# A change to a kernel

A Trainium2 kernel in Tile. Each change is traced through the code before it is run; then its result is given, and at the end why.

## The inputs

From the reference program:

~~~python
D_MODEL = 1024
BATCH = 1
SEQ = 256
DEPTH = 2
GRID_W = 64
CTX_LEN = 256
EPS = 1e-6
ROPE_BASE = 10000.0
Q_BLOCK = 128
MLA_HEADS = 8
MLA_Q_RANK = 256
MLA_KV_RANK = 256
MLA_NOPE = 64
MLA_ROPE = 32
MLA_V = 64
MLA_SCALE = (MLA_NOPE + MLA_ROPE) ** -0.5
DIFF_HEADS = 4
DIFF_DH = 64
SWA_HEADS = 8
SWA_KV_HEADS = 2
SWA_DH = 64
WINDOW = 128
SWA_BLOCK = WINDOW
D_FF = -(-8 * D_MODEL // (3 * 256)) * 256
N_BRANCH = 3
BRANCH_A = MLA_HEADS * MLA_V
BRANCH_B = DIFF_HEADS * 2 * DIFF_DH
BRANCH_C = SWA_HEADS * SWA_DH
KV_SPLITS = (MLA_KV_RANK, MLA_ROPE, 2 * DIFF_HEADS * DIFF_DH, DIFF_HEADS * 2 * DIFF_DH,
             SWA_KV_HEADS * SWA_DH, SWA_KV_HEADS * SWA_DH)
Q_SPLITS = (MLA_Q_RANK, 2 * DIFF_HEADS * DIFF_DH, SWA_HEADS * SWA_DH, N_BRANCH * D_MODEL)
KV_WIDTH = sum(KV_SPLITS)
IN_WIDTH = KV_WIDTH + sum(Q_SPLITS)
kernel_name = 'hybrid_mla_diff_swa_prefix_dit'
_drawn_inputs = setup_inputs
def setup_inputs(seed: int = 0) -> dict:
    key = jax.random.key(seed)
    ks = iter(jax.random.split(key, 32))
    L, D = DEPTH, D_MODEL
    def nrm(shape, std=1.0):
        return jax.random.normal(next(ks), shape, jnp.float32) * std
    def w(shape, fan_in, gain=1.0):
        return nrm(shape, gain * fan_in ** -0.5)
    def gain_vec(shape):
        return 1.0 + nrm(shape, 0.05)
    return {
        'x': nrm((BATCH, SEQ, D)),
        'c': nrm((BATCH, D)),
        'ctx': nrm((BATCH, CTX_LEN, D)),
        'c_ctx': nrm((D,)),
        'w_ada': w((L, D, 6 * D), D, 0.5),
        'b_ada': nrm((L, 6 * D), 0.05),
        'attn_pre_norm': gain_vec((L, D)),
        'attn_post_norm': gain_vec((L, D)),
        'ffn_pre_norm': gain_vec((L, D)),
        'ffn_post_norm': gain_vec((L, D)),
        'w_in': w((L, D, IN_WIDTH), D),
        'mla_q_norm': gain_vec((L, MLA_Q_RANK)),
        'w_uq': w((L, MLA_Q_RANK, MLA_HEADS * (MLA_NOPE + MLA_ROPE)), MLA_Q_RANK),
        'mla_kv_norm': gain_vec((L, MLA_KV_RANK)),
        'w_ukv': w((L, MLA_KV_RANK, MLA_HEADS * (MLA_NOPE + MLA_V)), MLA_KV_RANK),
        'diff_lambda': nrm((L, 4, DIFF_DH), 0.1),
        'diff_norm': gain_vec((L, 2 * DIFF_DH)),
        'swa_sink': nrm((L, SWA_HEADS), 0.5),
        'w_branch_a': w((L, BRANCH_A, D), BRANCH_A),
        'w_branch_b': w((L, BRANCH_B, D), BRANCH_B),
        'w_branch_c': w((L, BRANCH_C, D), BRANCH_C),
        'w_o': w((L, D, D), D),
        'w_gate_up': w((L, D, 2 * D_FF), D),
        'w_down': w((L, D_FF, D), D_FF),
    }
def setup_inputs(seed=0):
    import zlib
    import numpy as np
    out = dict(_drawn_inputs(seed))
    spreads = {}
    factors = {'ffn_post_norm': 2.788,
     'mla_q_norm': 8.0,
     'mla_kv_norm': 7.331,
     'diff_lambda': 6.965,
     'swa_sink': 200.0,
     'diff_norm': 8.0,
     'w_branch_c': 3.836}
    for name, (base, spread) in spreads.items():
        noise = np.random.default_rng([zlib.crc32(name.encode()), seed]).standard_normal(out[name].shape)
        drawn = base * np.exp(spread * noise) if base else spread * noise
        out[name] = jnp.asarray(drawn.astype(out[name].dtype))
    for name, factor in factors.items():
        out[name] = (out[name] * factor).astype(out[name].dtype)
    return out
~~~

## The kernel

This version passes the check below. Parts that the changes do not touch are left out, as marked.

~~~python
import math
from contextlib import ExitStack
import numpy as np
import concourse.bass as bass
import concourse.tile as tile
from concourse import mybir
from concourse._compat import with_exitstack
F32 = mybir.dt.float32
F32R = mybir.dt.float32r
BF16 = mybir.dt.bfloat16
AF = mybir.ActivationFunctionType
ALU = mybir.AluOpType
# ... lines 13 to 15 left out
P = 128
D = 1024
KD = D // P
# ... lines 19 to 27 left out
O_CKV, O_KR, O_DK, O_DV, O_SK, O_SV = 0, 256, 288, 800, 1312, 1440
# ... lines 29 to 67 left out
def trunk(ctx: ExitStack, tc: tile.TileContext, x, c, cx, c_ctx, w_ada, b_ada, attn_pre, attn_post,
          ffn_pre, ffn_post, w_in, q_norm, w_uq, kv_norm, w_ukv, diff_lambda, diff_norm, swa_sink,
          w_ba, w_bb, w_bc, w_o, w_gu, w_dn, const_a, const_b, out):
    nc = tc.nc
    cp = ctx.enter_context(tc.tile_pool(name="cp", bufs=1))
    wp = ctx.enter_context(tc.tile_pool(name="wp", bufs=2))
    bp = ctx.enter_context(tc.tile_pool(name="bp", bufs=1))
    sp = ctx.enter_context(tc.tile_pool(name="sp", bufs=2))
# ... lines 76 to 82 stand in the diff
        return bp.tile(shape, dt, tag="s8", bufs=11, name=name)
    def small(shape, name, bufs=3, dt=F32):
        return sp.tile(shape, dt, tag=name, bufs=bufs, name=name)
    def work():
        return sp.tile([P, 512], F32, tag="w2", bufs=7, name="work")
    ca = cp.tile([P, CA], F32, name="ca")
    nc.sync.dma_start(ca, const_a)
    ident, sel_f = ca[:, 0:128], ca[:, 128:130]
    vc = work()[:16, :P]
    nc.scalar.dma_start(vc[0:8], c.rearrange("o (t p) -> (o t) p", p=P))
    nc.scalar.dma_start(vc[8:16], c_ctx.rearrange("(t p) -> t p", p=P))
    vr = work()[:64, :P]
    nc.vector.memset(vr, 0.0)
    VAP, VFP, VQ, VKV, VDN = 0, 16, 32, 36, 40
    br = work()[:96, :P]
    nc.scalar.dma_start(br, b_ada.rearrange("l (t p) -> (l t) p", p=P))
# ... lines 99 to 107 left out
    def split_into(hi, lo, src, scale=None):
        if scale is None:
            nc.scalar.copy(hi, src)
# ... lines 111 to 116 left out
    def W(src, k, n, scale=None, keep=False, pieces=None, regroup=None):
        return {"src": pieces or [src], "k": k, "n": n, "scale": scale, "keep": keep, "regroup": regroup}
    def add(blocks, compute, tag=""):
        u = Unit(blocks, compute, tag)
        units.append(u)
        for b in blocks:
            b["unit"] = u
            flat.append(b)
    def do_load(b):
        r = wp.tile([P, 1024], F32, tag="raw", bufs=NRAW, name="raw")
# ... lines 127 to 132 left out
    def do_split(b):
# ... lines 134 to 136 left out
        else:
            hl = wp.tile([P, 2, 1024], F32R, tag="hl", bufs=NHL, name="hl")
        b["parts"] = [hl[:, i, :k * n].rearrange("p (k n) -> p k n", k=k) for i in range(2)]
        raw = b.pop("raw")
# ... lines 141 to 146 left out
        for o, c0, c1 in ((0, 0, m), (g * m, m, e)):
            hi, lo = (w[:, :, o:o + g * (c1 - c0)].rearrange("p k (g e) -> p k g e", g=g) for w in b["parts"])
            split_into(hi, lo, rv[:, :, :, c0:c1])
# ... lines 150 to 186 left out
    def flush():
        if fill["D"] is not None:
            for _ in fill["D"]:
                pass
        fill.update(D=None, acc=0.0)
    def start_fill(gen, rate):
        flush()
        fill.update(D=gen, n=rate, acc=0.0)
    def drive(n, side=None, ratio=1.0, at=()):
        acc, t, at = 0.0, 0.0, list(at)
        for _ in range(n):
            for cost in run_unit():
                fillers(cost)
                acc += cost * ratio
# ... lines 201 to 203 left out
                while side is not None and acc > 0:
# ... lines 205 to 207 left out
                    else:
                        acc -= v
        for _, f in at:
            f()
        if side is not None:
            for _ in side:
                pass
    def mm3(ps, a, b, asl, bsl, ks, first=True, last=True):
        for i, k in enumerate(ks):
            st, en = first and i == 0, last and i == len(ks) - 1
            nc.tensor.matmul(ps, lhsT=asl(a[0], k), rhs=bsl(b[0], k), start=st, stop=False)
            nc.tensor.matmul(ps, lhsT=asl(a[0], k), rhs=bsl(b[1], k), start=False, stop=False)
            nc.tensor.matmul(ps, lhsT=asl(a[1], k), rhs=bsl(b[0], k), start=False, stop=en)
            n = 1
            for s in ps.shape[1:]:
                n *= s
            yield 3 * n / 2400
    def now(gen):
        for _ in gen:
            pass
    def full(w, k):
        return w[:, k, :]
    def tok(t):
        return lambda w, k: w[:, k, t * P:(t + 1) * P]
    def cols(a, b):
        return lambda w, k: w[:, k, a:b]
    def rsqrt(ss, n, eps_n):
        r = small([P, n], f"rs{n}")
        nc.gpsimd.tensor_scalar(r, ss, eps_n, None, ALU.add)
        o = small([P, n], f"rq{n}")
        nc.gpsimd.tensor_tensor(o, r, mhalf[:, :n], ALU.pow)
        return o
    def sumsq(src, ss):
        j = work().bitcast(BF16)[:, :src.shape[-1]]
# ... lines 242 to 244 left out
    ps_ = bank("V")
# ... lines 246 to 249 left out
    def vectors():
        ps_ = bank("V")
# ... lines 252 to 257 left out
    def mod_finish(l, kind, q, m, pv):
        ns = pv.shape[-1]
        o = l * 48 + kind * 8 + 2 * q
        b = bt[:, o:o + 2].rearrange("p (f o) -> p f o", o=1).to_broadcast([P, 2, ns])
        mq = m[:, 2 * q:2 * q + 2, :ns]
        nc.vector.tensor_tensor(mq, pv, b, ALU.add)
        if kind in (1, 4):
            off = (VAP if kind == 1 else VFP) + 8 * l + 2 * q
            w = vt[:, off:off + 2].rearrange("p (f o) -> p f o", o=1).to_broadcast([P, 2, ns])
            nc.vector.scalar_tensor_tensor(mq, mq, 1.0, w, ALU.add, ALU.mult)
    def mod_tile(kind):
        return cp.tile([P, KD, 2], F32, tag=f"mod{kind}", name=f"mod{kind}")
    def ada_dve(l, kind, ns):
        gate = kind in (2, 5)
        m = bp.tile([P, 2, D], F32, tag="gw", bufs=1, name="gw") if gate else mod_tile(kind)
        mods[l, kind] = m
        src = w_ada[l]
        def raw(q, h):
            w = sp.tile([P, 4, 256], F32, tag="xt", bufs=2, name="aw")
            c0 = kind * D + q * 256
            nc.sync.dma_start(w, src[h * 512:(h + 1) * 512, c0:c0 + 256].rearrange("(k p) n -> p k n", p=P))
            return w
        nxt = raw(0, 0)
        for q in range(4):
            acc = sp.tile([P, 2, 256], F32, tag="acc", bufs=1, name="acc")
            if gate:
                bw = sp.tile([P, 2, 256], F32, tag="bw", bufs=1, name="bw")
                post = attn_post if kind == 2 else ffn_post
                c0 = kind * D + q * 256
                nc.sync.dma_start(bw[:, 0], b_ada[l:l + 1, c0:c0 + 256].to_broadcast([P, 256]))
                nc.sync.dma_start(bw[:, 1], post[l:l + 1, q * 256:(q + 1) * 256].to_broadcast([P, 256]))
            for h in range(2):
                w = nxt
                if (q, h) != (3, 1):
                    nxt = raw(q + h, 1 - h)
                for k in range(4):
                    for s in range(ns):
                        sc = siluc[:, s, 4 * h + k:4 * h + k + 1]
                        if h == 0 and k == 0:
                            nc.vector.tensor_scalar(acc[:, s], w[:, k], sc, None, ALU.mult)
                        else:
                            nc.vector.scalar_tensor_tensor(acc[:, s], w[:, k], sc, acc[:, s], ALU.mult, ALU.add)
                    yield 0.34 * ns
            yield 1.0
            yield 1.0
            ps = bank("T")
            if gate:
                for s in range(ns):
                    nc.tensor.matmul(ps[:, s * 256:(s + 1) * 256], lhsT=ones, rhs=acc[:, s], start=True, stop=True)
                pv = ps[:, :256 * ns].rearrange("p (s n) -> p s n", s=ns)
                mq = m[:, :ns, q * 256:(q + 1) * 256]
                nc.vector.tensor_tensor(mq, pv, bw[:, 0:1].to_broadcast([P, ns, 256]), ALU.add)
                for s in range(ns):
                    nc.vector.scalar_tensor_tensor(mq[:, s], mq[:, s], 32.0, bw[:, 1], ALU.mult, ALU.mult)
            else:
                n = 64 * ns
                for f in range(2):
                    for s in range(ns):
                        j = 32 * (f * ns + s)
                        nc.tensor.matmul(ps[j:j + 32, :P], lhsT=ones[:, :32], rhs=acc[:, s, f * P:(f + 1) * P], start=True, stop=True)
                sums = small([P, P], "sums", bufs=1)
                nc.scalar.copy(sums[:n], ps[:n, :P])
                yield 0.5
                ps = bank("T")
                nc.tensor.transpose(ps[:, :n], sums[:n], ident[:n, :n])
                mod_finish(l, kind, q, m, ps[:, :n].rearrange("p (f s z) -> p f s z", s=ns, z=32)[:, :, :, 0])
            yield 0.3
    def chain(*gens):
        for g in gens:
            yield from g
    cur = {}
    for t in range(4):
        src = cx if t < 2 else x
        cur[t] = src[0, (t % 2) * P:(t % 2 + 1) * P, :]
    def hT_tiles():
        return [bp.tile([P, KD, 512], F32R, tag="hT", bufs=2, name="hT") for _ in range(2)]
    def load_x(t):
        xt = sp.tile([P, D], F32, tag="xt", bufs=2, name="xt")
        nc.sync.dma_start(xt, cur[t])
        return xt
    def normed(xt):
        ss = small([P, 2], "ssn", bufs=4)
        for b in range(2):
            sumsq(xt[:, b * 512:(b + 1) * 512], ss[:, b:b + 1])
        sm = small([P, 1], "smn")
        nc.gpsimd.tensor_scalar(sm, ss[:, 0:1], ss[:, 1:2], D * EPS, ALU.add, ALU.add)
        r = small([P, 1], "rn")
        nc.gpsimd.tensor_tensor(r, sm, mhalf[:, :1], ALU.pow)
        xn = [work(), work()]
# ... lines 347 to 349 left out
    def transposed(xn, tag="T"):
        ps = bank(tag)
# ... lines 352 to 354 left out
    def modulate_T(xn, t, hT, col, ms, mb):
        s = 1 if t < 2 else 0
        for b in range(2):
            pv = transposed(xn[b], "TS"[b])
            f = work().rearrange("p (k n) -> p k n", k=4)
            ks = slice(4 * b, 4 * b + 4)
            for k in range(4):
                m, a = ms[:, 4 * b + k, s:s + 1], mb[:, 4 * b + k, s:s + 1]
                if b == 0:
                    nc.vector.tensor_scalar(f[:, k], pv[:, k], m, a, ALU.mult, ALU.add)
                else:
                    nc.scalar.activation(f[:, k], pv[:, k], AF.Identity, scale=m, bias=a)
            hi, lo = (w[:, ks, col:col + P] for w in hT)
            nc.scalar.copy(hi, f)
            (nc.gpsimd if b else nc.vector).tensor_tensor(lo, f, hi.bitcast(F32), ALU.subtract)
            yield 0.43
    def residual_early(y0):
        ss = small([P, 2], "ssy", bufs=5)
        sumsq(y0, ss[:, 0:1])
        return ss, y0
    def residual(t, early, y1, gw, xt):
        ss, y0 = early
        sumsq(y1, ss[:, 1:2])
        yg = [work(), work()]
        for h, y in enumerate((y0, y1)):
            nc.vector.tensor_tensor(yg[h], y, gw[:, 1 if t < 2 else 0, h * 512:(h + 1) * 512], ALU.mult)
        sm = small([P, 1], "smy")
        nc.gpsimd.tensor_scalar(sm, ss[:, 0:1], ss[:, 1:2], D * EPS, ALU.add, ALU.add)
        r = small([P, 1], "ry")
        nc.gpsimd.tensor_tensor(r, sm, mhalf[:, :1], ALU.pow)
        for h, g in enumerate(yg):
            hs = slice(h * 512, (h + 1) * 512)
            nc.vector.scalar_tensor_tensor(xt[:, hs], g, r, xt[:, hs], ALU.mult, ALU.add)
    xts = [sp.tile([P, D], F32, tag="xt", bufs=2, name="xt") for _ in range(2)] + [s8([P, D], F32, "xs") for _ in range(2)]
    zT = [s8([P, 4, 512], F32, "zT") for _ in range(2)]
    aws = {}
    def ada_load(kind, q):
        w = s8([P, 2, 4, 256], F32, "aw")
        for h in range(2):
            nc.sync.dma_start(w[:, h], w_ada[0, h * 512:(h + 1) * 512, kind * D + q * 256:kind * D + (q + 1) * 256]
                              .rearrange("(k p) n -> p k n", p=P))
        aws[kind, q] = w
# ... lines 397 to 404 left out
    hT = hT_tiles()
    mods[0, 1], mods[0, 0] = mod_tile(1), mod_tile(0)
    def first_norm():
        ss, xn, pt = {}, {}, {}
        def S(t):
# ... lines 410 to 420 left out
        def V(t):
            for b in range(2):
                dst = zT[b][:, :, t * P:(t + 1) * P]
# ... lines 424 to 430 left out
        ps = bank("S")
        for i, kind in enumerate((1, 0)):
# ... lines 433 to 440 left out
        ps = bank("S")
        for f in range(4):
            nc.tensor.matmul(ps[:, 2 * f:2 * f + 2], lhsT=asb[:, f * P:(f + 1) * P], rhs=sel_f, start=True, stop=True)
        for i, kind in ((1, 0), (0, 1)):
# ... lines 445 to 499 left out
    def constants():
        prepare(0)
        prepare(1)
        mk = work()[:, :256]
        nc.sync.dma_start(mk, const_b[:, 1024:1280])
        nc.sync.dma_start(sink, swa_sink.rearrange("l h -> (l h)").rearrange("(o n) -> o n", o=1).to_broadcast([P, DEPTH * 8]))
# ... lines 506 to 510 left out
    def rope(dst, ps, rows, cos, sin, mask):
        n = ps.shape[-1]
        sh = sp.tile([P, 256], F32, tag="rsh", bufs=2, name="rsh")[rows, :n]
        t1 = sp.tile([P, 256], F32, tag="rt1", bufs=2, name="rt1")[rows, :n]
# ... lines 515 to 517 left out
        nc.gpsimd.tensor_tensor(dst, t1, sh, ALU.add)
    def attend(steps):
        n = len(steps)
        d, e = steps[0].get("late", 4), steps[0].get("lag", 2)
        for j in range(n + d + 1):
            if j < n:
                steps[j]["S"]()
# ... lines 525 to 527 left out
            if 0 <= j - e < n and "T" in steps[j - e]:
                steps[j - e]["T"]()
                yield steps[j - e]["cost"][1]
            if 0 <= j - e - 1 < n and "V" in steps[j - e - 1]:
                steps[j - e - 1]["V"]()
# ... lines 533 to 536 left out
    def softmax_exp(st, ps, nk, sm, nm, floor=None):
# ... lines 538 to 540 left out
        st["p"] = work()
        nc.scalar.activation(st["p"][:, :nk], ps[:, :nk], AF.Exp, bias=nm, accum_out=sm)
    def p_T(st, nk, act):
        pt = bank("T")
        for k in range(nk // P):
            nc.tensor.transpose(pt[:, k * P:(k + 1) * P], st["p"][:, k * P:(k + 1) * P], ident)
        st["pT"] = work()
        if act:
            nc.scalar.copy(st["pT"][:, :nk], pt[:, :nk])
# ... lines 550 to 554 left out
            nc.tensor.matmul(av, lhsT=st["pT"][:, k * P:(k + 1) * P], rhs=v(k), start=k == 0, stop=k == n - 1)
    def out_T(o, f, oT, qts, scale=None):
        pt = bank("T")
        for i, t in enumerate(qts):
            nc.tensor.transpose(pt[:, i * P:(i + 1) * P], o[:, t], ident)
        n = P * len(qts)
        if f % 2 == 0:
            oT.append(s8([P, 2, 2, 512], F32R, "oT"))
        split_into(*[oT[f // 2][:, f % 2, j, 512 - n:512] for j in range(2)], pt[:, :n], scale)
# ... lines 564 to 570 stand in the diff
        qts = env["qts"]
        steps = []
        for f in range(4):
            hs = {}
            for t in qts:
                nk = 256 if t < 2 else 512
                pair = {}
                for m in range(2):
                    h = 2 * f + m
                    st = pair[m] = {"cost": (nk * passes / 2400, nk / P * 0.107, nk / P * 0.214), "late": 5, "lag": 3}
                    def S(st=st, h=h, t=t, nk=nk):
                        st["ps"] = bank("S")
# ... lines 583 to 585 left out
                            nc.tensor.matmul(st["ps"][:, :nk], lhsT=q, rhs=k, start=z == 0, stop=z == len(ops) - 1 and mk is None)
                        if mk is not None:
                            nc.tensor.matmul(st["ps"][:, mk[0] * P:(mk[0] + 1) * P], lhsT=identr, rhs=maskr[:, mk[1], :], start=False, stop=True)
                    def E(st=st, h=h, nk=nk, m=m, pair=pair):
                        if m == 0:
                            pair["sm"], pair["nm"] = small([P, 2], "sm2"), small([P, 2], "nm2")
# ... lines 592 to 596 left out
                        if sinks:
                            es = small([P, 2], "es")
                            nc.vector.tensor_tensor(es, nm, sk[0], ALU.add)
                            nc.scalar.activation(es, es, AF.Exp)
                            nc.vector.tensor_tensor(sm, sm, es, ALU.add)
                        rs = small([P, 2], "rsd")
# ... lines 603 to 609 left out
                    def T(st=st, nk=nk, m=m):
                        p_T(st, nk, m)
                    st.update(S=S, E=E, T=T)
                    if m:
                        def V(f=f, t=t, nk=nk, hs=hs, pair=pair):
                            if t == qts[0]:
                                hs["av"] = bank("V")
# ... lines 617 to 626 left out
                        st["V"] = V
# ... lines 628 to 632 left out
    def diff_steps(l, env):
        qts, nq = env["qts"], len(env["qts"])
        steps = []
        for h in range(4):
            hs = {}
            for i, t in enumerate(qts):
                nk = 256 if t < 2 else 512
                pair = {}
                for m in range(2):
                    st = {"cost": (nk * 2 / 2400, nk / P * 0.107, nk / P * 0.214), "late": 8, "lag": 3}
                    pair[m] = st
                    def S(st=st, h=h, t=t, nk=nk, m=m):
                        st["ps"] = bank("S")
                        ops = stacked(env["dQ", h], env["dA", h], env["dB"][:, h], m, t, nk)
                        for z, (q, k) in enumerate(ops):
                            nc.tensor.matmul(st["ps"][:, :nk], lhsT=q, rhs=k, start=z == 0, stop=z == 1)
                    def E(st=st, nk=nk, m=m, pair=pair):
                        if m == 0:
                            pair["sm"] = small([P, 2], "sm2")
                        softmax_exp(st, st["ps"], nk, pair["sm"][:, m:m + 1], small([P, 1], "nmd", bufs=4))
                        if m == 0:
                            return
                        rs = small([P, 2], "rsd")
# ... lines 656 to 660 left out
                    st.update(S=S, E=E)
                    if m == 1:
                        def T(st=st, nk=nk):
                            p_T(st, nk, 1)
                        def V(st=st, h=h, nk=nk, i=i, hs=hs):
                            if i == 0:
                                hs["av"] = bank("V")
                            weigh(st, nk, hs["av"][:, i * P:(i + 1) * P], lambda k: env["dv"][:, k, h * P:(h + 1) * P])
                            if i < nq - 1:
                                return
                            o = hs["o"] = work().rearrange("p (t e) -> p t e", e=P)
                            ob = o[:, qts[0]:4]
                            nc.scalar.copy(ob, hs["av"][:, :P * nq].rearrange("p (t e) -> p t e", e=P))
                            sq = work().rearrange("p (t e) -> p t e", e=P)
                            nc.gpsimd.tensor_tensor(sq[:, :nq], ob, ob, ALU.mult)
                            ssd = small([P, 4], "ssd")
                            nc.vector.tensor_reduce(ssd[:, :nq], sq[:, :nq], AX.X, ALU.add)
                            rq = rsqrt(ssd[:, :nq], nq, P * EPS)
                            nc.vector.tensor_tensor(ob, ob, rq.rearrange("p (t o) -> p t o", o=1).to_broadcast([P, nq, P]), ALU.mult)
                        st.update(T=T, V=V)
# ... lines 681 to 684 left out
    def mixers(l):
        env = L[l]
# ... lines 687 to 692 left out
        wl = w_in[l]
        def norm_T(ps, n, t, dst, wcol, extra=None):
            ss = small([P, 1], "ssn", bufs=4)
            sumsq(ps[:, :256], ss)
            rq = rsqrt(ss, 1, 256 * EPS)
            zn = work()
# ... lines 699 to 702 left out
            pt = bank("TS"[t % 2] if l else "S")
# ... lines 704 to 707 left out
            for i in range(2):
                src = pt[:, i * P:(i + 1) * P]
                o = [d[:, i, t * P:(t + 1) * P] for d in dst]
# ... lines 711 to 715 left out
        def kr_out(t, ps):
            dst = env["krT"][64:96, t * P:(t + 1) * P]
            if t < 2:
                nc.scalar.copy(dst, ps)
            else:
                cs = slice((t - 2) * P, (t - 1) * P)
                rope(dst, ps, slice(64, 96), c32[:, cs], s32[:, cs], SH8)
        def two_part(tag):
            t_ = s8([P, 2, 2, 512], F32R, tag)
            return [t_[:, 0], t_[:, 1]]
        CK = ((0, 3), (3, 6), (6, 8))
        def later(gens):
            for g in gens:
                next(g, None)
        if l == 0:
            def ckv(j):
# ... lines 732 to 738 stand in the diff
                        if j == 3:
                            env["nt", t] = norm_T(env["pc"][t], 288, t, env["ckvT"], 2, kr_out)
                            next(env["nt", t])
                return f
            def cq(j):
                def f(parts):
                    if j == 0:
                        env["cqT"] = two_part("cqT")
                        env["pq"] = [bank(tag) for tag in "TV"]
                    for t in range(4):
                        ps = env["pq"][t // 2][:, t % 2 * 256:t % 2 * 256 + 256]
                        yield from mm3(ps, [a[:, 2 * j:2 * j + 2] for a in env["hT"]], parts, tok(t), full, range(2),
                                       j == 0 and t % 2 == 0, j == 3 and t % 2 == 1)
                        if j == 3:
                            env["nq", t] = norm_T(ps, 256, t, env["cqT"], 0)
                            if t % 2:
                                next(env["nq", t - 1])
                                next(env["nq", t])
                return f
            for j in range(4):
                rows = wl[256 * j:256 * j + 256]
                add([W(rows[:, 0:288], 2, 288)], ckv(j), "ckv")
                add([W(rows[:, O_CQ:O_CQ + 256], 2, 256)], cq(j), "cq")
        else:
            def ck(t):
                def f(*parts):
                    if t == 2:
                        env["ck"] = parts
                        env["ckvT"], env["krT"] = two_part("ckvT"), s8([P, 512], F32, "krT")
                        env["cqT"] = two_part("cqT")
                    ps = bank()
                    for j, (k0, k1) in enumerate(CK):
                        yield from mm3(ps[:, :288], [a[:, k0:k1] for a in env["hT"]], env["ck"][j], tok(t), full, range(k1 - k0), j == 0, j == 2)
                    env["nt", t] = norm_T(ps, 288, t, env["ckvT"], 2, kr_out)
                    next(env["nt", t])
                    if t < 2:
                        return
                    ps = bank()
                    for j in range(2):
                        yield from mm3(ps[:, :256], [a[:, 4 * j:4 * j + 4] for a in env["hT"]], env["ck"][3 + j], tok(t), full, range(4), j == 0, j == 1)
                    env["nq", t] = norm_T(ps, 256, t, env["cqT"], 0)
                    next(env["nq", t])
                return f
            blocks = [W(wl[k0 * P:k1 * P, 0:288], k1 - k0, 288, keep=True) for k0, k1 in CK]
            blocks += [W(wl[512 * j:512 * j + 512, O_CQ:O_CQ + 256], 4, 256) for j in range(2)]
            for t in (2, 3, 0, 1):
                add(blocks if t == 2 else [], ck(t), "ck")
        def rotated(ps, n0):
            n = 512 - n0
            r = work()
            if n0 == 0:
                nc.scalar.copy(r[:, 0:256], ps[:, 0:256])
            rope(r[:, 256:512], ps[:, n - 256:n], slice(0, P), c64, s64, SH16)
            return r
        def proj_T(parts, n0):
            ps = bank()
            yield from mm3(ps[:, :512 - n0], parts, env["hT"], full, cols(n0, 512), range(KD))
            env["r"] = rotated(ps, n0)
        def stack_k(A, B, r):
            for m in range(2):
                rows, other = slice(64 * m, 64 * m + 64), slice(64 - 64 * m, 128 - 64 * m)
                nc.scalar.copy(A[rows, m], r[rows])
                nc.vector.tensor_tensor(B[rows], r[rows], A[rows, m].bitcast(F32), ALU.subtract)
                (nc.vector, nc.gpsimd)[m].tensor_copy(A[other, m], A[rows, m].bitcast(F32))
        def stack_q(Q, r, n0):
            cs = slice(n0, 512)
            for m in range(2):
                rows, other = slice(64 * m, 64 * m + 64), slice(64 - 64 * m, 128 - 64 * m)
                nc.scalar.copy(Q[rows, m, cs], r[rows, cs])
# ... lines 808 to 818 left out
            def f(parts):
                if h == 0:
                    env["dB"] = s8([P, 4, 512], F32R, "dB")
                qa = s8([P, 4, 512], F32R, "dQA")
                env["dQ", h], env["dA", h] = qa[:, 0:2], qa[:, 2:4]
                ps = bank()
                yield from with_due(mm3(ps, parts, env["hT"], full, full, range(KD)), h)
                stack_k(env["dA", h], env["dB"][:, h], rotated(ps, 0))
            return f
        def dq(h):
            def f(parts):
                yield from with_due(proj_T(parts, TQ0), 4 + h)
                stack_q(env["dQ", h], env["r"], TQ0)
            return f
        def add_dk(h):
            add([W(wl[:, O_DK + P * h:O_DK + P * h + P], KD, P)], dk(h), "dk")
        def add_dq(h):
            add([W(wl[:, O_DQ + P * h:O_DQ + P * h + P], KD, P, 0.125)], dq(h), "dq")
# ... lines 837 to 840 left out
        def ukv(g):
            def f(parts):
                if g == 0:
                    env["mv"] = s8([P, 4, 512], F32, "mv")
                kT = env["kT", g] = s8([P, 4, 512], F32, "kT")
                for h in range(0, 4, 2):
                    ps = bank()
                    yield from mm3(ps, parts, env["ckvT"], cols(h * 64, h * 64 + 128), full, range(2))
                    nc.scalar.copy(kT[0:64, h, :], ps[0:64])
                    nc.scalar.copy(kT[0:64, h + 1, :], ps[64:128])
                for t in range(4):
                    ps = bank()
                    yield from mm3(ps[:, :256], env["ckvT"], parts, tok(t), cols(256, 512), range(2))
                    nc.vector.tensor_copy(env["mv"][:, t, g * 256:(g + 1) * 256], ps[:, :256])
                for h in range(4):
                    nc.vector.tensor_copy(kT[64:96, h, :], env["krT"][64:96])
            return f
        def uq(g):
            def f(parts):
                qT = env["qT", g] = s8([P, 4, 512], F32, "qT")
                for h in range(0, 4, 2):
                    ps = bank()
                    yield from mm3(ps[:, :NQ], parts, env["cqT"], cols(h * 64, h * 64 + 128), cols(TQ0, 512), range(2))
                    nc.scalar.copy(qT[0:64, h, TQ0:512], ps[0:64, :NQ])
                    nc.scalar.copy(qT[0:64, h + 1, TQ0:512], ps[64:128, :NQ])
                ps = bank()
                yield from mm3(ps[:, :NQ], parts, env["cqT"], cols(256, 384), cols(TQ0, 512), range(2))
                r = work()
                rope(r[:, :256], ps[:, NQ - 256:NQ], slice(0, P), c32, s32, SH8)
                for h in range(4):
                    rows = slice(32 * h, 32 * h + 32)
                    if not last:
                        nc.scalar.copy(qT[64:96, h, 0:256], ps[rows, 0:256])
                    nc.vector.tensor_copy(qT[64:96, h, 256:512], r[rows, :256])
            return f
        for g in range(2):
            add([W(w_ukv[l][:, g * 512:(g + 1) * 512], 2, 512, regroup=(4, 64))], ukv(g), "ukv")
            add([W(w_uq[l][:, g * 384:(g + 1) * 384], 2, 384, regroup=(4, 64))], uq(g), "uq")
# ... lines 879 to 885 left out
        def sk(parts):
            t_ = s8([P, 3, 512], F32R, "sk")
            env["sA"], env["sB"] = t_[:, 0:2], t_[:, 2]
            yield from proj_T(parts, 0)
            stack_k(env["sA"], env["sB"], env["r"])
        def sv(parts):
            ps = bank()
            yield from mm3(ps, parts, env["hT"], full, full, range(KD))
            env["vT"] = work()
            nc.scalar.copy(env["vT"], ps)
        def sv_T():
            env["sv"] = sp.tile([P, 512], F32, tag="sv", bufs=1, name="sv")
            pt = bank()
            for t in range(4):
                nc.tensor.transpose(pt[:, t * P:(t + 1) * P], env["vT"][:, t * P:(t + 1) * P], ident)
            nc.scalar.copy(env["sv"], pt)
        def sq(i):
            def f(parts):
                if i % 2 == 0:
                    env["sQ", i // 2] = s8([P, 2, 2, 512], F32R, "sQ")
                yield from proj_T(parts, TQ0)
                stack_q(env["sQ", i // 2][:, i % 2], env["r"], TQ0)
                if i == 0:
                    sv_T()
            return f
        def add_swa():
            add([W(wl[:, O_SK:O_SK + P], KD, P)], sk, "s")
            add([W(wl[:, O_SV:O_SV + P], KD, P)], sv, "s")
# ... lines 914 to 934 stand in the diff
                yield from mm3(ps[:, :NQ], parts, env["hT"], full, cols(TQ0, 512), range(KD))
                env["gt", i % 2] = work()[:, :NQ]
                nc.scalar.activation(env["gt", i % 2], ps[:, :NQ], AF.Tanh, scale=0.5)
            return f
        def branch(bi, i0):
            def f(parts):
                if bi == 0 and i0 == 0:
                    env["acc"] = [s8([P, 4, 512], F32, "acc") for _ in range(2)]
                if bi == 2 and i0 % 4 == 0:
                    env["mh", i0 // 4] = s8([P, 4, 512], F32R, "mh")
                    env["ml", i0 // 4] = s8([P, 4, 512], F32R, "ml")
                for j in range(2):
                    i = i0 + j
                    ps = bank()
                    oT = env["oT", "abc"[bi]]
                    yield from mm3(ps[:, :NQ], parts, (0, 1), cols(P * j, P * j + P),
                                   lambda w, k: oT[k // 2][:, k % 2, w, TQ0:512], range(4))
                    g, a = env["gt", j], env["acc"][i // 4][:, i % 4, TQ0:512]
                    nc.vector.scalar_tensor_tensor(g if bi else a, g, 1.0, ps[:, :NQ], ALU.add, ALU.mult)
                    if bi == 1:
                        nc.gpsimd.tensor_tensor(a, a, g, ALU.add)
                    if bi == 2:
                        nc.vector.tensor_tensor(g, a, g, ALU.add)
                        split_into(env["mh", i // 4][:, i % 4, TQ0:512], env["ml", i // 4][:, i % 4, TQ0:512], g, 0.5)
            return f
        for bi, wb in enumerate((w_ba, w_bb, w_bc)):
            for i in range(0, 8, 2):
                for j in range(2):
                    o = O_G + D * bi + P * (i + j)
                    add([W(wl[:, o:o + P], KD, P)], gate(i + j), "gate")
                add([W(wb[l][:, P * i:P * i + 256], 4, 256)], branch(bi, i), "branch")
            if bi == 0:
                add_swa()
        def wo(t):
            def f(*parts):
                first = t == qts[0]
                if first:
                    env["wo"] = parts
                    env["xt"] = {q: load_x(q) for q in qts[:2]}
                y = [bank(), bank()]
                order = [(k, hf) for k in range(KD) for hf in range(2)] if first else [(k, hf) for hf in range(2) for k in range(KD)]
                for k, hf in order:
                    a = [env[m, k // 4][:, k % 4, t * P:(t + 1) * P] for m in ("mh", "ml")]
                    b = [w[:, 0, hf * 512:(hf + 1) * 512] for w in env["wo"][k]]
                    yield from mm3(y[hf], a, b, lambda w, k: w, lambda w, k: w, [0], k == 0, k == KD - 1)
                    if (k, hf) == (KD - 1, 0):
                        early = residual_early(y[0])
                env["ch", t] = post(t, early, y[1])
                next(env["ch", t])
            return f
        def post(t, early, y1):
            xt = env["xt"][t]
            residual(t, early, y1, mods[l, 2], xt)
            xd = dp.tile([P, D], F32, name=f"xd{l}_{t}")
# ... lines 989 to 997 left out
            yield from modulate_T(xn, t, env["hF"], i * P, mods[l, 4], mods[l, 3])
        env["wo_blocks"] = [W(w_o[l][k * P:(k + 1) * P, :], 1, D, keep=k < KD - 1) for k in range(KD)]
        for t in qts:
            add(env["wo_blocks"] if t == qts[0] else [], wo(t), "wo")
        def gu(i, g):
            def f(parts):
                ps = env["gu", g] = bank()
                yield from mm3(ps[:, :NQ], parts, env["hF"], full, cols(0, NQ), range(KD))
                if g:
                    gu_out(i, env["gu", 0], env["gu", 1])
            return f
        def gu_first(*parts):
            h = NQ // 2
            pss = [bank() for _ in range(4)]
            for hf in range(2):
                for j in range(4):
                    yield from mm3(pss[j][:, hf * h:hf * h + h], parts[j], env["hF"], full, cols(hf * h, hf * h + h), range(KD))
                    if hf and j % 2:
                        gu_out(j // 2, pss[j - 1], pss[j])
        def gu_out(i, pg, pu):
            if i % 2 == 0:
                env["aT"] = s8([P, 2, 2, 512], F32R, "aT")
            aT = env["aT"]
            sg = work()[:, :NQ]
            nc.scalar.activation(sg, pg[:, :NQ], AF.Silu)
# ... lines 1023 to 1025 left out
        def wgu(i, g, keep=False):
            return W(w_gu[l][:, DFF * g + P * i:DFF * g + P * (i + 1)], KD, P, keep=keep)
        lead = 0 if last else 2
        if lead:
            add([wgu(0, 0), wgu(0, 1), wgu(1, 0), wgu(1, 1, True)], gu_first, "gu")
        for i in range(lead, NF):
            for g in range(2):
                add([wgu(i, g)], gu(i, g), "gu")
        KO = 14
        order = qts if last else [2, 3, 0, 1]
# ... lines 1036 to 1042 stand in the diff
                        yield from mm3(env["y", t, hf], [a[:, i * P:(i + 1) * P] for a in env["a", k + j]],
                                       [w[:, j, :] for w in parts], lambda w, k_: w, lambda w, k_: w, [0], k + j == 0,
                                       hf == 0 and k + j == NF - 1)
                if hf == 0 and k == NF - 2:
                    for t in order:
                        env["early", t] = residual_early(env["y", t, 0])
            return f
        def down_last(t):
            def f(*parts):
                i = qts.index(t)
                if t == order[0]:
                    env["dl"] = parts
                    env["xt"] = {q: load_x(q) for q in order[:2]}
                for k in range(KO, NF):
                    yield from mm3(env["y", t, 1], [a[:, i * P:(i + 1) * P] for a in env["a", k]],
                                   [w[:, k % 2, :] for w in env["dl"][(k - KO) // 2]], lambda w, k_: w, lambda w, k_: w, [0],
                                   False, k == NF - 1)
                env["ch", t] = post2(t)
                next(env["ch", t])
            return f
        def post2(t):
            xt = env["xt"][t]
            residual(t, env["early", t], env["y", t, 1], mods[l, 5], xt)
            i = order.index(t)
# ... lines 1067 to 1070 left out
            if t >= 2:
                xd = dp.tile([P, D], F32, name=f"xe{l}_{t}")
# ... lines 1073 to 1075 left out
            if i + 2 < len(order):
                env["xt"][order[i + 2]] = load_x(order[i + 2])
            if i == 0:
                L[l + 1]["hT"] = hT_tiles()
            yield 0
            yield from modulate_T(xn, t, L[l + 1]["hT"], t * P, mods[l + 1, 1], mods[l + 1, 0])
        for hf in range(2):
            for k in range(0, NF if hf == 0 else KO, 2):
                add([W(w_dn[l][k * P:(k + 2) * P, hf * 512:(hf + 1) * 512], 2, 512)], down(hf, k), "dn")
        blocks = [W(w_dn[l][k * P:(k + 2) * P, 512:1024], 2, 512, keep=True) for k in range(KO, NF, 2)]
        for t in order:
            add(blocks if t == order[0] else [], down_last(t), "dl")
    def prepare(l):
        env = L[l]
        lam_init = 0.8 - 0.6 * math.exp(-0.3 * l)
        dl = work()[:, :256].rearrange("p (a b) -> p a b", a=4)
        nc.sync.dma_start(dl, diff_lambda[l:l + 1].to_broadcast([P, 4, 64]))
        dpr = work()[:, :128].rearrange("p (a b) -> p a b", a=2)
        nc.vector.tensor_tensor(dpr, dl[:, 0::2, :], dl[:, 1::2, :], ALU.mult)
        dsm = small([P, 2], "dsm", bufs=1)
        nc.vector.tensor_reduce(dsm, dpr, AX.X, ALU.add)
        dex = small([P, 2], "dex", bufs=1)
        nc.scalar.activation(dex, dsm, AF.Exp)
        lam = env["lam"] = small([P, 1], "lam", bufs=2)
        nc.vector.tensor_scalar(lam, dex[:, 0:1], dex[:, 1:2], lam_init, ALU.subtract, ALU.add)
    def norm_weights(l):
        env = L[l]
        lam_init = 0.8 - 0.6 * math.exp(-0.3 * l)
        dnw = env["dnw"] = small([P, 1], "dnw", bufs=2)
        nc.vector.tensor_scalar(dnw, vt[:, VDN + l:VDN + l + 1], (1.0 - lam_init) * math.sqrt(128.0), None, ALU.mult)
        qnw = env["qnw"] = small([P, 4], "qnw", bufs=2)
# ... lines 1107 to 1117 left out
    for l in range(DEPTH):
        env = L[l]
# ... lines 1120 to 1137 left out
        if l == 0:
            start_fill(chain(ada_dve(0, 4, 2), ada_dve(0, 3, 2), ada_dve(0, 2, 2)), FR[0])
        else:
            start_fill(ada_dve(1, 2, 1), FR[2])
        drive(count(("ukv", "uq", "dk", "dq", "dv")), attend(mla), R1[l])
        drive(count(("gate", "branch", "s")) - 24, attend(diff_steps(l, env)), R2[l])
# ... lines 1144 to 1149 left out
        flush()
        for i, t in enumerate(qts):
            ch = L[l]["ch", qts[i - 1]] if i else None
            drive(1, at=[(9.2, lambda: next(ch, None)), (10.1, lambda: next(ch, None))] if i else ())
        ch = L[l]["ch", qts[-1]]
        if not last:
            drive(1, at=[(9.0, lambda: next(ch, None)), (9.9, lambda: next(ch, None))])
            start_fill(chain(ada_dve(0, 5, 2), ada_dve(1, 1, 2), ada_dve(1, 0, 2), ada_dve(1, 4, 1), ada_dve(1, 3, 1)), FR[1])
        else:
            next(ch, None)
# ... lines 1160 to 1167 stand in the diff
            drive(2)
        else:
            drive(1)
            drive(1)
            drive(1, at=[(4.0, lambda: next(L[0]["ch", 2], None)), (5.0, lambda: next(L[0]["ch", 2], None))])
            drive(1, at=[(4.0, lambda: next(L[0]["ch", 3], None)), (5.0, lambda: next(L[0]["ch", 3], None))])
            L[l]["ch"] = {t: L[0]["ch", t] for t in range(4)}
_INS = ["x", "c", "ctx", "c_ctx", "w_ada", "b_ada", "attn_pre_norm", "attn_post_norm", "ffn_pre_norm",
        "ffn_post_norm", "w_in", "mla_q_norm", "w_uq", "mla_kv_norm", "w_ukv", "diff_lambda", "diff_norm",
        "swa_sink", "w_branch_a", "w_branch_b", "w_branch_c", "w_o", "w_gate_up", "w_down"]
def kernel(**inputs):
    import concourse.bacc as bacc
    from concourse.bass_utils import run_bass_kernel_spmd
    nc = bacc.Bacc("TRN2", target_bir_lowering=False, num_devices=1)
    arrays, args = {}, []
    for name, a in [(n, inputs[n]) for n in _INS] + list(zip(("const_a", "const_b"), _constants())):
        a = np.ascontiguousarray(a)
        arrays[f"in_{name}"] = a
        args.append(nc.dram_tensor(f"in_{name}", a.shape, mybir.dt.from_np(a.dtype), kind="ExternalInput").ap())
    args.append(nc.dram_tensor("out_x", (1, NTOK, D), F32, kind="ExternalOutput").ap())
# ... lines 1188 to 1191 left out
~~~

## The check

Each version is built for the chip and then run in the instruction-level simulator with its race detector on. The run must end, and the outputs must be finite and agree with the reference within bounds. A version can fail by a data race, a semaphore race, a deadlock, NaN or inf, wrong values, a read of memory that it has not written, or a refusal by the build. The simulator fills memory that was never written with NaN and refuses most reads of bytes that still belong to an earlier tile. Tile gives a tile its slot at its first write; tiles of one tag take their slots in the order in which the code first writes them, while other ready work may be reordered; a deadlock over slots is found when the kernel is built. The race detector takes semaphore waits and drains, with what follows from them, as order. Queue order serves between TensorE's matmuls and transposes, except in the row-tile case below; on another engine it does not order a compute instruction's write after an earlier compute instruction's read, whatever the distance. It also counts as data races, when nothing orders them, two engines on one PSUM bank and 32-partition quadrant, reads included; two matmuls from different row tiles of one tiling mode into one bank and quadrant; and two Pool instructions in which different Q7 cores both read or both write the same 16 partitions, the cores being counted from each operand's start partition. A wait on an engine's compute instruction covers its earlier compute instructions. Most reads of SBUF or PSUM bytes last written under another tensor's name are refused, padding included.

## Change 1, to the kernel above

~~~diff
--- before.py
+++ after.py
@@ -76,7 +76,7 @@
     pp = ctx.enter_context(tc.tile_pool(name="pp", bufs=1, space=PSUM))
     dp = ctx.enter_context(tc.tile_pool(name="dp", bufs=1, space=DRAM))
     ctx.enter_context(tc.manual_schedule(engines={mybir.EngineType.PE, mybir.EngineType.SP}))
-    BANKS = {"g": 4, "S": 2, "T": 1, "V": 1}
+    BANKS = {"g": 3, "S": 2, "T": 2, "V": 1}
     def bank(tag="g"):
         return pp.tile([P, 512], F32, tag=tag, bufs=BANKS[tag], name=f"ps{tag}")
     def s8(shape, dt, name):
@@ -564,7 +564,7 @@
     L = [{} for _ in range(DEPTH)]
     DUE = {0: {4: ("nt", 0), 6: ("nt", 1)}, 1: {0: ("nt", 2), 2: ("nt", 3), 4: ("nq", 0), 6: ("nq", 1)}, 4: {0: ("nq", 2), 2: ("nq", 3)}}
     ST = (2.0,3.5)
-    FR = (0.42, 0.53, 0.21, 0.2)
+    FR = (0.42, 0.8, 0.21, 0.2)
     R1, R2, R3 = (0.9, 0.6), (0.45, 0.45), (0.75, 0.9)
     L[0]["hT"] = hT
     def head64_steps(l, env, bn, passes, qk, v, sinks, mask):
@@ -732,7 +732,7 @@
                 def f(parts):
                     if j == 0:
                         env["ckvT"], env["krT"] = two_part("ckvT"), s8([P, 512], F32, "krT")
-                        env["pc"] = [bank() for _ in range(4)]
+                        env["pc"] = [bank(tag) for tag in "gggT"]
                     for t in range(4):
                         yield from mm3(env["pc"][t][:, :288], [a[:, 2 * j:2 * j + 2] for a in env["hT"]], parts, tok(t), full,
                                        range(2), j == 0, j == 3)
@@ -914,21 +914,23 @@
             for i in range(4):
                 o = [O_SQ + 256 * g + 64 * i for g in range(2)]
                 add([W(None, KD, P, 0.125, pieces=[wl[:, a:a + 64] for a in o])], sq(i), "s")
-        def dv(j):
-            def f(parts):
-                if j == 0:
+        def dv(c):
+            def f(*parts):
+                if c == 0:
                     env["dv"] = s8([P, 4, 512], F32, "dv")
-                    env["pv"] = [bank() for _ in range(4)]
                 for t in range(4):
-                    yield from mm3(env["pv"][t], [a[:, 2 * j:2 * j + 2] for a in env["hT"]], parts, tok(t), full, range(2), j == 0, j == 3)
-                    if j == 3:
-                        if t % 2:
-                            nc.scalar.copy(env["dv"][:, t], env["pv"][t])
-                        else:
-                            nc.vector.tensor_copy(env["dv"][:, t], env["pv"][t])
+                    ps = bank()[:, :256]
+                    for j in range(2):
+                        yield from mm3(ps, [a[:, 4 * j:4 * j + 4] for a in env["hT"]], parts[j], tok(t), full, range(4), j == 0, j == 1)
+                    dst = env["dv"][:, t, c * 256:(c + 1) * 256]
+                    if t % 2:
+                        nc.scalar.copy(dst, ps)
+                    else:
+                        nc.vector.tensor_copy(dst, ps)
             return f
-        for j in range(4):
-            add([W(wl[256 * j:256 * j + 256, O_DV:O_DV + 512], 2, 512)], dv(j), "dv")
+        for c in range(2):
+            o = O_DV + 256 * c
+            add([W(wl[512 * j:512 * j + 512, o:o + 256], 4, 256) for j in range(2)], dv(c), "dv")
         def gate(i):
             def f(parts):
                 ps = bank()
@@ -1036,7 +1038,7 @@
         def down(hf, k):
             def f(parts):
                 if k == 0:
-                    for t, tag in zip(order, "gggg" if hf == 0 else "TSSV"):
+                    for t, tag in zip(order, "gggT" if hf == 0 else "TSSV"):
                         env["y", t, hf] = bank(tag)
                 for i, t in enumerate(qts):
                     for j in range(2):
@@ -1160,8 +1162,8 @@
             next(ch, None)
             start_fill(ada_dve(1, 5, 1), FR[3])
         drive(count(("gu",)))
+        flush()
         drive(NF // 2)
-        flush()
         drive(count(("dn",)))
         L[l]["ch"] = {}
         if last:
~~~

### Trace

1. Hunks in order.
 - BANKS: tag "g" 4 to 3 slots, "T" 1 to 2; "S" 2 and "V" 1 stay. Each tile is [P, 512] F32, one 2 KiB bank.
 - FR[1]: fill rate 0.53 to 0.8.
 - ckv, layer 0: `env["pc"]` takes banks "gggT" in place of four "g".
 - dv: two column-half units with two blocks each replace four row-quarter units. One "g" bank per token tile replaces four held banks.
 - down, hf 0: accumulators "gggT" in place of "gggg".
 - flush moves ahead of `drive(NF // 2)`.

2. Space in PSUM: 3 + 2 + 2 + 1 = 8 banks of 2 KiB per partition. The Trainium skill's PSUM page gives 8 banks, so the total is exact and fits.

3. ckv with cq at layer 0. ckv(0) first writes pc[0..2] in the three "g" slots and pc[3] in one "T" slot. cq(0) then takes `[bank(tag) for tag in "TV"]`, the second "T" slot and the "V" slot. All six stay open through j = 3. Does another "T" or "g" tile get its first write in between? The units added alternate ckv and cq, and their printed bodies open no other "T" or "g" bank. `norm_T` uses `bank("TS"[t % 2] if l else "S")`, so "S" in layer 0. The drive lines around this part are left out, but nothing printed puts a "T" user there. At j = 3 the first part of norm_T takes pc[t]. No cycle is visible.

4. dv operands. Each block is `wl[512 * j:512 * j + 512, o:o + 256]` with k = 4 and n = 256, so 1024 elements per partition, matching raw [P, 1024]. c = 0 takes columns 800 to 1055, and c = 1 takes 1056 to 1311, ending at O_SK = 1312. For j = 0 the stationary slices are hT[:, 0:4], for j = 1 hT[:, 4:8]; `full(w, k)` picks rows 0 to 3 of parts[j]. The contraction covers all eight k tiles. `start` is set at j = 0, k = 0 only, and `stop` at j = 1, k = 3 only. Multi-block units with `*parts` already exist in `ck`, `wo` and `gu_first`.

5. dv destination. `env["dv"][:, t, c * 256:(c + 1) * 256]` is written for t = 0 to 3 and c = 0, 1, which fills [P, 4, 512]. `weigh` reads `env["dv"][:, k, h * P:(h + 1) * P]` in diff_steps, which the next `drive` starts after the "dv" units. All bytes are written first. Each bank is released by a ScalarE or VectorE copy, so the fourth `bank()` of a unit waits only on the copy of t = 0, 1 or 2, which depends on earlier matmuls. This closes.

6. Other holders of "g" now that only 3 slots exist. `wo`: `y = [bank(), bank()]`; the next unit's pair needs a fourth slot. It waits on the release of the previous y[0], whose readers are in `residual_early` and in `residual`, the latter issued by `next(env["ch", t])`, both before the next unit's matmuls. These readers are not on TensorE and need only earlier matmuls. It closes. `gu(i, g)` holds two banks until `gu_out`. It closes as well.

7. `gu_first`. The line is `pss = [bank() for _ in range(4)]`, with the default tag "g". Are all four open together? The loops run hf outside j:
 - hf = 0, j = 0: writes pss[0][:, 0:h], first write, slot 1 of 3.
 - hf = 0, j = 1: pss[1], slot 2.
 - hf = 0, j = 2: pss[2], slot 3.
 - hf = 0, j = 3: pss[3], first write, needs a fourth slot.
 - hf = 1, j = 0: writes pss[0][:, h:2h].
 - hf = 1, j = 1: writes pss[1], then `if hf and j % 2: gu_out(0, pss[0], pss[1])`.
 - hf = 1, j = 2 and 3: pss[2] and pss[3], then gu_out(1, ...).
 With 4 slots every tile had its own. With 3, the write at hf = 0, j = 3 must wait for pss[0], pss[1] or pss[2] to be released.

8. What releases them? A tile's release depends on all its accessors. pss[0] still has the matmuls of hf = 1, j = 0 and the reads in gu_out(0, ...); pss[1] has hf = 1, j = 1 and that gu_out; pss[2] has hf = 1, j = 2 and gu_out(1, ...). Every one of these needs matmuls that stand after the blocked write. Could the scheduler move hf = 1, j = 0 and 1 ahead of the j = 3 write? `tc.manual_schedule(engines={mybir.EngineType.PE, mybir.EngineType.SP})` names TensorE among the engines kept in written order, so the blocked matmul stands in front of them. Matmuls also start and complete in program order on the chip by the Trainium skill's TensorE page. The cycle is pss[3]'s first write, release of a "g" bank, later TensorE matmul, pss[3]'s first write.

9. Is `gu_first` reached? `lead = 0 if last else 2`; layer 0 is not the last of DEPTH = 2, so `add([...], gu_first, "gu")` runs, and `drive(count(("gu",)))` emits it. The diff leaves its body unchanged, and no hunk gives it a "T" bank. Slots left over from `wo` make the shortage no smaller, since 3 is the maximum.

10. down, remaining check. At hf = 0 it holds three "g" and one "T"; at hf = 1, "TSSV" takes the other "T", two "S" and the "V". All eight banks are held, and `post2(2)` releases one "g" and one "T" before its `transposed` with "T". The flush before `drive(NF // 2)` finishes the fill, whose `ada_dve` opens "T" banks, ahead of the down units. FR only changes the interleaving. No separate fault here.

11. Weighing. The dv rewrite and the bank reassignment of ckv and down are consistent. The one place that still asks for four simultaneous "g" banks is `gu_first`, and with three it cannot proceed on any schedule that keeps TensorE in written order. It needs no data and no timing; a cycle over slots is found while building. The forecast is a deadlock.

Verdict before the run: it deadlocks (chance of passing: 3 in 100).

### Result

The version deadlocked.

~~~text
DeadlockException: Deadlock detected!
Tile raw_6003 (needed by I-6004, InstDMACopy from kernel.py::131) is waiting for a slot of tag 'raw' (without tag= or offset=, a tile's tag is its name) of pool 'wp' (bufs=3); all of that tag's slots are held by raw_5349, raw_5759, raw_5761.
Tile hl_5994 (needed by I-5995, InstTensorCopy from kernel.py::110) is waiting for a slot of tag 'hl' (without tag= or offset=, a tile's tag is its name) of pool 'wp' (bufs=3); all of that tag's slots are held by hl_5337, hl_5342, hl_5753.
Tile psg_5766 (needed by I-5839, InstMatmult from kernel.py::218) is waiting for a slot of tag 'g' of pool 'pp' (bufs=3); all of that tag's slots are held by psg_5763, psg_5764, psg_5765.
If the tiles on a line above must be live at the same time, raise bufs= for their tag or give some of them another tag.
  line 1190, in kernel: with tile.TileContext(nc) as tc:
~~~

## Trying a fix

Steps 7 and 8 found it: psg_5766, needed by matmult I-5839, is `pss[3]`; psg_5763 to psg_5765 fill tag 'g' (bufs=3). The raw and hl waits stand behind it. A repair must give `pss[3]` the second "T" bank.

~~~diff
--- before.py
+++ after.py
@@ -1011,5 +1011,5 @@
         def gu_first(*parts):
             h = NQ // 2
-            pss = [bank() for _ in range(4)]
+            pss = [bank(tag) for tag in "gggT"]
             for hf in range(2):
                 for j in range(4):
~~~

The four tiles then fit three "g" slots and one "T" slot, so no first write waits on later TensorE work. The new risk is the fill, whose `ada_dve` also opens "T" banks. It keeps the other slot, and each of its banks is read out by ScalarE or VectorE before the next is needed, so one slot serves. PSUM stays at eight banks. A later fault hidden by the early stop, around `down` or left-out lines, remains possible but less likely. Chance of passing: 86 in 100.

The patched version passed the check.

The patched version passed the check, which confirms that the slot shortage was the fault; it was not run on a chip. The patch cures it and keeps the change whole. The forecast's risk, "the fill", is false here: `flush()` runs before the `wo` units and `start_fill` follows the drive that emits `gu_first`. What shares "T" there is `transposed` in `modulate_T`, now left one slot. The run shows that the second "T" bank is enough, not that a repair "must" use it. No other printed place needs mending.

## Why change 1 failed

The deciding rule is in the code: a tag with bufs=3 cannot hold four tiles live together, and `tc.manual_schedule` names PE, so a release that needs a later matmul cannot come first. In the kernel before the change, `"g": 4` protected the same lines.

On a chip. The build stops while the instructions are being ordered, so no program exists and nothing reaches a chip.

The trace in hindsight. The forecast of a deadlock was right. Steps 7 and 8 decided it.

Step 9 names the wrong line in "`drive(count(("gu",)))` emits it": the loop over `qts` has driven the `wo` units, so the `drive(1, at=[(9.0, ...` that follows it under `if not last:` already emits `gu_first`, the next unit. Its conclusion that layer 0 reaches `gu_first` stands.

Step 3 rested partly on left-out drive lines. The patched version keeps 3 "g" slots, so neither the doubt of step 3 nor the holders that step 6 counts deadlocked it.

To carry over. When a change lowers the slot count of a PSUM tag, count in every user of that tag, unchanged ones included, how many tiles are first written before the first can be released. Where TensorE keeps written order, a release that needs a later matmul cannot come to the rescue.
